# A change to a kernel

A Trainium2 kernel in Tile for eight cores. Each change is traced through the code before it is run; then its result is given, and at the end why.

## The inputs

From the reference program:

~~~python
D_MODEL = 2048
BATCH = 1
SEQ = 256
DEPTH = 1
N_HEADS_TOTAL = 16
HEAD_DIM = D_MODEL // N_HEADS_TOTAL
SWA_HEADS = 6
SWA_KV_HEADS = 2
SWA_GROUP = SWA_HEADS // SWA_KV_HEADS
WINDOW = 128
MOBA_HEADS = 4
MOBA_BLOCK = 256
MOBA_TOPK = 3
MOBA_Q_CHUNK = 64
DIFF_HEADS = 6
DIFF_QK_DIM = HEAD_DIM // 2
DIFF_V_DIM = HEAD_DIM
DIFF_Q_BLOCK = 128
MIX_WIDTH = (SWA_HEADS + MOBA_HEADS) * HEAD_DIM + DIFF_HEADS * DIFF_V_DIM
IN_SPLITS = (SWA_HEADS * HEAD_DIM, SWA_KV_HEADS * HEAD_DIM, SWA_KV_HEADS * HEAD_DIM,
             MOBA_HEADS * HEAD_DIM, MOBA_HEADS * HEAD_DIM, MOBA_HEADS * HEAD_DIM,
             DIFF_HEADS * 2 * DIFF_QK_DIM, DIFF_HEADS * 2 * DIFF_QK_DIM, DIFF_HEADS * DIFF_V_DIM)
IN_WIDTH = sum(IN_SPLITS)
IN_OFFSETS = tuple(int(o) for o in np.cumsum(IN_SPLITS)[:-1])
REL_BUCKETS = 32
REL_EXACT = REL_BUCKETS // 2
REL_MAX_DIST = 128
N_GROUPS = 4
EXPERTS_PER_GROUP = 8
N_EXPERTS = N_GROUPS * EXPERTS_PER_GROUP
TOP_E = 2
D_EXPERT = 512
def setup_float32(seed: int = 0) -> dict:
    key = jax.random.key(0)
    ks = jax.random.split(key, 24)
    def nrm(k, shape, scale):
        return jax.random.normal(k, shape, jnp.float32) * scale
    return {
        'x': nrm(ks[0], (BATCH, SEQ, D_MODEL), 1.0),
        'p': nrm(ks[1], (DEPTH, BATCH, SEQ, PLE_DIM), 1.0),
        'rel_bias': nrm(ks[2], (REL_BUCKETS, N_HEADS_TOTAL), 0.5),
        'g_final': 1.0 + nrm(ks[3], (D_MODEL,), 0.05),
        'g_mix': 1.0 + nrm(ks[4], (DEPTH, D_MODEL), 0.05),
        'w_in': nrm(ks[5], (DEPTH, D_MODEL, IN_WIDTH), D_MODEL ** -0.5),
        'swa_sinks': nrm(ks[6], (DEPTH, SWA_HEADS), 0.5),
        'lam_q1': nrm(ks[7], (DEPTH, DIFF_QK_DIM), 0.1),
        'lam_k1': nrm(ks[8], (DEPTH, DIFF_QK_DIM), 0.1),
        'lam_q2': nrm(ks[9], (DEPTH, DIFF_QK_DIM), 0.1),
        'lam_k2': nrm(ks[10], (DEPTH, DIFF_QK_DIM), 0.1),
        'diff_subln': 1.0 + nrm(ks[11], (DEPTH, DIFF_V_DIM), 0.05),
        'w_out': nrm(ks[12], (DEPTH, MIX_WIDTH, D_MODEL), MIX_WIDTH ** -0.5),
        'g_ffn': 1.0 + nrm(ks[13], (DEPTH, D_MODEL), 0.05),
        'w_group': nrm(ks[14], (DEPTH, D_MODEL, N_GROUPS), D_MODEL ** -0.5),
        'w_expert': nrm(ks[15], (DEPTH, D_MODEL, N_EXPERTS), D_MODEL ** -0.5),
        'w1': nrm(ks[16], (DEPTH, N_EXPERTS, D_MODEL, D_EXPERT), D_MODEL ** -0.5),
        'w3': nrm(ks[17], (DEPTH, N_EXPERTS, D_MODEL, D_EXPERT), D_MODEL ** -0.5),
        'w2': nrm(ks[18], (DEPTH, N_EXPERTS, D_EXPERT, D_MODEL), D_EXPERT ** -0.5),
        'g_ple': 1.0 + nrm(ks[19], (DEPTH, D_MODEL), 0.05),
        'w_ple_gate': nrm(ks[20], (DEPTH, D_MODEL, D_MODEL), D_MODEL ** -0.5),
        'w_ple_proj': nrm(ks[21], (DEPTH, PLE_DIM, D_MODEL), PLE_DIM ** -0.5),
    }
def setup_float32(seed=0):
    import zlib
    import numpy as np
    out = dict(_drawn_inputs(seed))
    spreads = {}
    factors = {'swa_sinks': 8.0, 'lam_q2': 4.545, 'lam_k2': 8.0, 'g_ple': 7.002}
    for name, (base, spread) in spreads.items():
        noise = np.random.default_rng([zlib.crc32(name.encode()), seed]).standard_normal(out[name].shape)
        drawn = base * np.exp(spread * noise) if base else spread * noise
        out[name] = __import__('jax').numpy.asarray(drawn.astype(out[name].dtype))
    for name, factor in factors.items():
        out[name] = (out[name] * factor).astype(out[name].dtype)
    return out
def setup_inputs():
    return {k: jnp.asarray(v).astype(jnp.bfloat16) for k, v in setup_float32(0).items()}
~~~

## The kernel

This version passes the check below. Parts that the changes do not touch are left out, as marked.

~~~python
from contextlib import ExitStack, contextmanager
import ml_dtypes
import numpy as np
from concourse import mybir
import concourse.bass as bass
from concourse.libnrt import PhysicalAddress, get_dma_mask_from_physical, logical_to_physical_core_id
A8 = ("core_a", "core_b", "hbm")
BF = mybir.dt.bfloat16
F32 = mybir.dt.float32
U32 = mybir.dt.uint32
AF = mybir.ActivationFunctionType
OP = mybir.AluOpType
AX = mybir.AxisListType
GROUPS = [list(range(8))]
KB = 1024
EPS = 1e-6
NEG = -1e30
C = 64
def input_shard_spec():
    return {
        "w1": (None, A8, None, None),
        "w3": (None, A8, None, None),
        "w2": (None, A8, None, None),
        "w_out": (None, None, A8),
        "w_ple_gate": (None, None, A8),
        "w_ple_proj": (None, None, A8),
        "w_group": (None, A8, None),
        "w_expert": (None, A8, None),
    }
def _bucket(n):
    n = np.maximum(n, 0)
    nf = np.maximum(n, 1).astype(np.float32)
    large = 16 + (np.log(nf / np.float32(16)) / np.float32(np.log(8.0)) * np.float32(16)).astype(np.int32)
    return np.where(n < 16, n, np.minimum(large, 31))
def _tables():
    ct = np.zeros((8, 128, 12), np.float32)
    for c in range(8):
        diff, swa = c >= 5, c < 3
        if diff:
            ct[c, :64, 0] = 64 ** -0.5
            ct[c, 64:, 1] = 64 ** -0.5
        else:
            ct[c, :, 0] = 128 ** -0.5
        ct[c, :, 2] = 1.0 if diff else 0.0
        ct[c, :, 3] = 0.0 if diff else 1.0
        ct[c, :, 4] = 0.8 if diff else 0.0
        ct[c, :, 5] = 1.0 if swa else 0.0
        ct[c, :, 6] = 0.0 if swa else NEG
        ct[c, :, 10] = c
        for t in range(2):
            ct[c, :, 8 + t] = t * 128 + np.arange(128) - 32 * c
    oh = np.zeros((2, 33, 384), np.float32)
    for kind in range(2):
        for m in range(384):
            dist = 255 - m
            ok = dist >= 0 and (kind == 0 or dist < 128)
            if ok:
                oh[kind, int(_bucket(np.array(dist))), m] = 1.0
            else:
                oh[kind, 32, m] = NEG
    cst = np.zeros((128, 448), np.float32)
    cst[:, 320:448] = np.eye(128)[::-1]
    cst[:, 0:128] = np.eye(128)
    cst[:, 128:256] = np.triu(np.ones((128, 128)), 1)
    cst[:, 256:320] = np.arange(64)[None]
    b = ml_dtypes.bfloat16
    return ct, oh.astype(b), cst.astype(b)
def kernel(tc, ins, outs):
    nc = tc.nc
    V, S, G, T = nc.vector, nc.scalar, nc.gpsimd, nc.tensor
# ... lines 71 to 77 left out
    dr = es.enter_context(tc.tile_pool(name="dr", bufs=1, space=bass.MemoryType.DRAM))
    nm = [0]
    def at(off, shape, dt, name):
        return sb.tile(shape, dt, name=name, offset=off)
    class Bump:
        def __init__(self, lo, hi):
            self.o, self.hi = lo, hi
        def __call__(self, shape, dt, name):
            n = int(np.prod(shape[1:])) * (2 if dt == BF else 4)
            o = self.o
            self.o += (n + 31) // 32 * 32
            assert self.o <= self.hi, (name, self.o, self.hi)
            return at(o, shape, dt, name)
    def bank(shape, name, dt=F32):
        return ps.tile(shape, dt, name=name, tag="b")
    keep = Bump(160 * KB, 179 * KB)
    early = Bump(179 * KB, 206 * KB)
    e3r = Bump(96 * KB, 128 * KB)
    w2r = Bump(128 * KB, 160 * KB)
    bulk_hist = []
    DEPTH = 3
    def bulk(out, in_, pace=DEPTH):
        i = nc.sync.dma_start(out=out, in_=in_)
        if len(bulk_hist) >= pace:
            tc.add_manual_dep(
                i.ins, bulk_hist[-pace].ins.name,
                mybir.DependencyInfo(mybir.DependencyClass.Sync, mybir.DependencyReason.DATA),
                reason="pace bulk loads",
            )
        if bulk_hist:
            tc.add_manual_dep(
                i.ins, bulk_hist[-1].ins.name,
                mybir.DependencyInfo(mybir.DependencyClass.NoSync, mybir.DependencyReason.DATA),
                reason="order bulk loads",
            )
        bulk_hist.append(i)
        return i
# ... lines 115 to 121 left out
    for t in range(2):
        bulk(x_sb[:, t, :], xv[:, t, :])
    pid = nc.sync.partition_id()
    pid_g = nc.gpsimd.partition_id()
    pid_v = nc.vector.partition_id()
    def ge(p, n):
        return (p + (8 - n)) // 8
    g3, g4, g5, g6, g7 = [ge(pid, n) for n in (3, 4, 5, 6, 7)]
    bnd = lambda e, hi: e.with_bounds(min_val=0, max_val=hi)
    snap = lambda e, hi: nc.sync.snap(bnd(e, hi), min_val=0, max_val=hi)
    q_off = snap(pid * 256 + g3 * 512 + g5 * 1024, 5120 - 256)
    k_off = snap(g3 * 1024 + g4 * 256 + g5 * 1536 + g6 * 256 + g7 * 256 + 768, 5120 - 256)
# ... lines 134 to 139 left out
    for k4 in range(4):
        for j, off in enumerate((q_off, k_off, v_off)):
            bulk(win[:, k4 * 4:k4 * 4 + 4, j * 256:j * 256 + 256], wv[:, k4 * 4:k4 * 4 + 4, bass.ds(off, 256)])
    wov = ins["w_out"][0].rearrange("(k p) n -> p k n", p=128)
    for k8 in range(2):
        bulk(wout[:, k8 * 8:k8 * 8 + 8, :], wov[:, k8 * 8:k8 * 8 + 8, :])
    cst = keep([128, 448], BF, "cst")
    S.dma_start(out=cst[:], in_=cst_d[:, :])
    g16 = early([16, 3, 128], BF, "g16")
    S.dma_start(out=g16[:, 0, :], in_=ins["g_mix"][0].rearrange("(k p) -> k p", p=128))
    oh = early([33, 384], BF, "oh")
    isw = nc.gpsimd.snap(bnd(1 - ge(pid_g, 3), 1), min_val=0, max_val=1)
    G.dma_start(out=oh[:], in_=oh_d[bass.ds(isw, 1)].rearrange("o p c -> p (o c)"))
    rb = keep([33, 2], BF, "rb")
    V.memset(rb[:], 1.0)
    G.dma_start(out=rb[0:32, :], in_=ins["rel_bias"][:, bass.ds(pid_g * 2, 2)])
    ct = keep([128, 12], F32, "ct")
    G.dma_start(out=ct[:], in_=ct_d[bass.ds(pid_g, 1)].rearrange("o p c -> p (o c)"))
    sinks = keep([128, 2], BF, "sinks")
    smin = nc.gpsimd.snap(bnd(pid_g * 2 - (ge(pid_g, 3) + ge(pid_g, 4) + ge(pid_g, 5) + ge(pid_g, 6) + ge(pid_g, 7)) * 2, 4), min_val=0, max_val=4)
    G.dma_start(out=sinks[:], in_=ins["swa_sinks"][0, bass.ds(smin, 2)].partition_broadcast(128))
    lamt = early([128, 4, 64], BF, "lamt")
    for i, n in enumerate(("lam_q1", "lam_k1", "lam_q2", "lam_k2")):
        G.dma_start(out=lamt[:, i, :], in_=ins[n][0].partition_broadcast(128))
    subg = keep([128, 1], BF, "subg")
    G.dma_start(out=subg[:], in_=ins["diff_subln"][0].rearrange("(p o) -> p o", o=1))
    for i, n in ((1, "g_ffn"), (2, "g_ple")):
        G.dma_start(out=g16[:, i, :], in_=ins[n][0].rearrange("(k p) -> k p", p=128))
    xsl_off = keep.o
    keep.o += 1024
    ident = cst[:, 0:128]
    tri = cst[:, 128:256]
    iotab = cst[:, 256:320]
    flip = cst[:, 320:448]
    onesb = keep([128, 128], BF, "onesb")
    V.memset(onesb[:], 1.0)
    onesf = early([128, 128], F32, "onesf")
    V.memset(onesf[:], 1.0)
    mhalf = keep([128, 4], F32, "mhalf")
    V.memset(mhalf[:], -0.5)
    warm = keep([128, 2], F32, "warm")
    S.activation(warm[:, 0:1], mhalf[:, 0:1], AF.Exp)
    identft = keep([128, 128], F32, "identf")
    V.tensor_copy(identft[:], ident)
    identf = identft[:]
    iotat = keep([128, 64], F32, "iotaf")
# ... lines 186 to 189 left out
    gmixf, gfff = gallf[:, 0, :], gallf[:, 1, :]
    def gvec(lo, hi):
        gtp = bank([128, 3, 16], "gtp0", BF)
        for i in range(lo, hi):
            T.transpose(gtp[:, i, :], g16[:, i, :], cst[0:16, 0:16])
        V.tensor_copy(gall[:, lo:hi, :], gtp[:, lo:hi, :])
        V.tensor_copy(gallf[:, lo:hi, :], gall[:, lo:hi, :])
    gvec(0, 1)
    def rsqrt(out, in_, n, name):
        V.tensor_scalar(out, in_, 1.0 / n, EPS, OP.mult, OP.add)
        G.tensor_tensor(out, out, mhalf[:, 0:out.shape[1]], OP.pow)
    for k4 in range(4):
        tp = bank([128, 4, 256], "tp", BF)
        for t in range(2):
            for kk in range(4):
                T.transpose(tp[:, kk, t * 128:t * 128 + 128], x_sb[:, t, (k4 * 4 + kk) * 128:(k4 * 4 + kk) * 128 + 128], ident)
        if k4 % 2 == 0:
            V.tensor_tensor(
                xT[:, k4 * 4:k4 * 4 + 4, :], tp[:],
                gmix[:, k4 * 4:k4 * 4 + 4].unsqueeze(2).to_broadcast([128, 4, 256]), OP.mult)
        else:
            for kk in range(4):
                S.activation(xT[:, k4 * 4 + kk, :], tp[:, kk, :], AF.Copy, scale=gmixf[:, k4 * 4 + kk:k4 * 4 + kk + 1])
    bps = bank([2, 384], "bps")
    T.matmul(bps[:], rb[:], oh[:], start=True, stop=True)
    brow = early([2, 384], BF, "brow")
    V.tensor_copy(brow[:], bps[:])
    bdram = dr.tile([2, 384], BF, name="bdram")
    G.dma_start(out=bdram[:], in_=brow[:])
    Bt = early([128, 2, 256], BF, "Bt")
    bap = bdram[:]
    G.dma_start(out=Bt[:], in_=bass.AP(tensor=bap.tensor, offset=bap.offset, ap=[[1, 128], [384, 2], [1, 256]]))
    wr = keep([128, 2, 36], BF, "wr")
    G.dma_start(out=wr[:, :, 0:4], in_=ins["w_group"][0].rearrange("(k p) n -> p k n", p=128))
    G.dma_start(out=wr[:, :, 4:36], in_=ins["w_expert"][0].rearrange("(k p) n -> p k n", p=128))
# ... lines 225 to 228 left out
    for t in range(2):
        S.activation(junkx[:], x_sb[:, t, :], AF.Square, accum_out=ssx[:, t:t + 1])
    rsqrt(rsx[:], ssx[:], 2048, "rsx")
    qp, kp, vp = bank([128, 2, 256], "qp"), bank([128, 2, 256], "kp"), bank([128, 2, 256], "vp")
    def proj(k4):
        for j, dst in ((0, qp), (1, kp)):
            for h in range(2):
                for k in range(k4 * 4, k4 * 4 + 4):
                    T.matmul(dst[:, h, :], win[:, k, j * 256 + h * 128:j * 256 + h * 128 + 128], xT[:, k, :],
                             start=(k == 0 and h == 0), stop=(k == 15), skip_group_check=True)
        for t in range(2):
            for k in range(k4 * 4, k4 * 4 + 4):
                T.matmul(vp[:, t, :], xT[:, k, t * 128:t * 128 + 128], win[:, k, 512:768],
                         start=(k == 0 and t == 0), stop=(k == 15), skip_group_check=True)
# ... lines 243 to 279 left out
    for t in range(2):
        n = 128 * (t + 1)
        for h in range(2):
# ... lines 283 to 289 left out
            P = early([128, 2, n], BF, f"P{t}{h}")
# ... lines 291 to 306 left out
    def gather(dsts):
        with tc.collective(replica_groups=GROUPS, shared_outs=dsts, sems=len(dsts)) as cc:
            def send(i, src):
                inc = cc.remote_dma_broadcast_einops(dsts[i], src, remote_sem=cc.sems[i], repeat="R p f -> S p R f")
                cc.wait_inc(cc.sems[i], inc, acquire=[dsts[i]])
            yield send
    def warmup(n, src, name):
        wt = bank([128, 256], "warm")
        for i in range(n):
            T.matmul(wt[:], ident, src, start=True, stop=True)
    hc = lambda ap: ap.rearrange("p (h c) -> p h c", h=2)
    yall = yallt
    with gather([yall[:, t] for t in range(2)]) as send:
        for t in range(2):
# ... lines 321 to 323 left out
            for h in range(2):
                P = Pt[t, h]
# ... lines 326 to 329 left out
                aT = tmp([128, 2, n], BF, f"aT{t}{h}")
                (S.copy if h == 0 else V.tensor_copy)(aT[:], ap[:])
                aTs.append(aT)
            V.tensor_tensor(hc(esk[:, o4]), hc(nmx[:, o4]), sk[:].unsqueeze(2).to_broadcast([128, 2, 2]), OP.add)
            S.activation(esk[:, o4], esk[:, o4], AF.Exp)
            V.tensor_tensor(sums[:, o4], sums[:, o4], esk[:, o4], OP.add)
            V.reciprocal(rc[:, o4], sums[:, o4])
            V.tensor_scalar(hc(rc[:, o4])[:, :, 1], hc(rc[:, o4])[:, :, 1], nlam[:, 0:1], None, OP.mult)
            pv = bank([128, 2, 2, 128], "pv")
            for h in range(2):
# ... lines 340 to 342 left out
            for h in range(2):
                o = t * 4 + h * 2
                i = t * 2 + h
                V.tensor_scalar(yf[:, i, :], pv[:, h, 1, :], rc[:, o + 1:o + 2], None, OP.mult)
                V.scalar_tensor_tensor(yf[:, i, :], pv[:, h, 0, :], rc[:, o:o + 1], yf[:, i, :], OP.mult, OP.add)
                S.activation(junk[:, 0:128], yf[:, i, :], AF.Square, accum_out=ssy[:, i:i + 1])
            i2 = slice(t * 2, t * 2 + 2)
            rsqrt(fy[:, i2], ssy[:, i2], 128, "fy")
            V.tensor_scalar(fy[:, i2], fy[:, i2], ct[:, 2:3], ct[:, 3:4], OP.mult, OP.add)
            V.tensor_tensor(yn[:, i2, :], yf[:, i2, :], fy[:, i2].unsqueeze(2).to_broadcast([128, 2, 128]), OP.mult)
            ytp = bank([128, 2, 128], "ytp", BF)
            for h in range(2):
                T.transpose(ytp[:, h, :], yn[:, t * 2 + h, :], ident)
            S.activation(ysend[:, t, :], ytp[:].rearrange("p a b -> p (a b)"), AF.Copy, scale=gs[:, 0:1])
            send(t, ysend[:, t, :])
# ... lines 358 to 360 left out
    hT = keep([128, 2, 256], F32, "hT")
    hall = at(179 * KB, [128, 2, 8, 166], F32, "hall")
    with gather([hall[:, t] for t in range(2)]) as send:
        for t in range(2):
            hp = bank([128, 256], "hp")
# ... lines 366 to 369 left out
            S.copy(hsend[:, t, 0:128].bitcast(BF), hs[:, t, :])
            S.activation(junk[:, 0:256], hs[:, t, :], AF.Square, accum_out=hsend[:, t, 164:165])
            htp = bank([128, 2, 128], "htp")
            for dt_ in range(2):
# ... lines 374 to 383 left out
def _moe(s):
    tc, nc, ins, outs = s["tc"], s["nc"], s["ins"], s["outs"]
    V, S, G, T = s["V"], s["S"], s["G"], s["T"]
    at, Bump, bank, bulk, gather, rsqrt = s["at"], s["Bump"], s["bank"], s["bulk"], s["gather"], s["rsqrt"]
    ident, identf, tri, onesb, junk, iota, iotab = s["ident"], s["identf"], s["tri"], s["onesb"], s["junk"], s["iotat"], s["iotab"]
    pid_v, hall, ct = s["pid_v"], s["hall"], s["ct"]
    gff, gfff, gpl, gplf = s["gff"], s["gfff"], s["gpl"], s["gallf"][:, 2, :]
    keep, mhalf = s["keep"], s["mhalf"]
    e1r = Bump(32 * KB, 64 * KB)
    e2r = Bump(64 * KB, 96 * KB)
    late = Bump(179 * KB, 206 * KB)
    w1s = [at(e * 32 * KB, [128, 16, 512], BF, f"w1_{e}") for e in range(4)]
    w3s = [at(e * 32 * KB + 16 * KB, [128, 16, 512], BF, f"w3_{e}") for e in range(4)]
    WB = (512, 512, 512, 256, 256)
    DB = (0, 512, 1024, 1536, 1792)
    NB = len(WB)
    w2c = [at(o * KB, [128, 4, 4, w], BF, f"w2_{j}") for j, (o, w) in enumerate(zip((128, 144, 0, 16, 24), WB))]
    w1v = ins["w1"][0].rearrange("e (k p) f -> e p k f", p=128)
    w3v = ins["w3"][0].rearrange("e (k p) f -> e p k f", p=128)
    w2v = ins["w2"][0].rearrange("e (k p) d -> e p k d", p=128)
    for e in range(4):
        for t, v in ((w1s[e], w1v), (w3s[e], w3v)):
            for q in range(4):
                bulk(t[:, q * 4:q * 4 + 4, :], v[e, :, q * 4:q * 4 + 4, :])
    w2m = ins["w2"][0].rearrange("e (k p) d -> p (e k) d", p=128)
    def load_w2(j):
        w = WB[j]
        n = 512 // w if j < NB - 1 else 1
        for e in range(0, 4, n):
            bulk(w2c[j][:, e:e + n, :, :].rearrange("p e k d -> p (e k) d"), w2m[:, e * 4:e * 4 + n * 4, DB[j]:DB[j] + w],
                 3 if j < NB - 1 else (3, 4, 4, 5)[e])
    new = keep
    hallb = hall[:, :, :, 0:128].bitcast(BF)
    late.o += 10624
    sm = new([128, 2, 37], F32, "sm")
    for t in range(2):
        V.tensor_reduce(sm[:, t, :], hall[:, t, :, 128:165].rearrange("p r n -> p n r"), AX.X, OP.add)
    rs = new([128, 2], F32, "rs")
    rsqrt(rs[:], sm[:, :, 36], 2048, "rs")
    u = late([128, 2, 8, 256], BF, "u")
    for t in range(2):
        S.activation(u[:, t], hallb[:, t], AF.Copy, scale=rs[:, t:t + 1])
    lg = new([128, 2, 36], F32, "lg")
    V.tensor_tensor(lg[:], sm[:, :, 0:36], rs[:].unsqueeze(2).to_broadcast([128, 2, 36]), OP.mult)
    gl = new([128, 2, 8], F32, "gl")
    V.memset(gl[:], -3e38)
# ... lines 430 to 456 left out
    A = new([128, 2, 32], BF, "Amat")
    V.tensor_tensor(A[:], oh1[:, :, 0, :], oh1[:, :, 1, :], OP.add)
    spin = bank([128, 256], "spin")
    for i in range(36):
        T.matmul(spin[:], onesb[:], hallb[:, 0, i % 8, :], start=True, stop=True)
    pp = bank([128, 2, 32], "posp")
    T.matmul(pp[:, 0, :], tri, A[:, 0, :], start=True, stop=True)
    T.matmul(pp[:, 1, :], onesb[:], A[:, 0, :], start=True, stop=False)
    T.matmul(pp[:, 1, :], tri, A[:, 1, :], start=False, stop=True)
    pl = new([128, 2, 4], F32, "pl")
    lo = pid_v * 4
    V.scalar_tensor_tensor(pl[:], A[:, :, bass.ds(lo, 4)], -1000.0, pp[:, :, bass.ds(lo, 4)], OP.mult, OP.add)
    V.tensor_scalar(pl[:], pl[:], 1000.0, None, OP.add)
    D = new([128, 2, 4, C], BF, "D")
    for t in range(2):
        V.tensor_tensor(D[:, t], iota[:].unsqueeze(1).to_broadcast([128, 4, C]), pl[:, t, :].unsqueeze(2).to_broadcast([128, 4, C]), OP.is_equal)
    cnt = bank([128, 32], "cnt")
    for t in range(2):
        T.matmul(cnt[:], onesb[:], A[:, t, :], start=(t == 0), stop=(t == 1))
    most = new([128, 1], F32, "most")
    V.tensor_reduce(most[:], cnt[:, bass.ds(lo, 4)], AX.X, OP.max)
    over = new([128, 2], mybir.dt.int32, "over")
    V.tensor_scalar(over[:, 0:1], most[:], float(-C), 0.0, OP.add, OP.max)
    V.tensor_copy(over[:, 1:2], ct[:, 10:11])
    xg = late([128, 16, 4 * C], BF, "xg")
    uf = u[:].rearrange("p t r d -> p t (r d)")
    for k2 in range(8):
# ... lines 484 to 488 left out
        if k2 % 2 == 0:
            V.tensor_tensor(xg[:, k2 * 2:k2 * 2 + 2, :], xp[:], gff[:, k2 * 2:k2 * 2 + 2].unsqueeze(2).to_broadcast([128, 2, 256]), OP.mult)
        else:
            for kk in range(2):
                S.activation(xg[:, k2 * 2 + kk, :], xp[:, kk, :], AF.Copy, scale=gfff[:, k2 * 2 + kk:k2 * 2 + kk + 1])
# ... lines 494 to 496 left out
    gw = new([128, 2], F32, "gw")
    V.tensor_reduce(gw[:], gd[:], AX.X, OP.add)
    V.reciprocal(gw[:], gw[:])
    e2 = new([128, 2], F32, "e2")
    V.tensor_tensor(e2[:], et[:, :, 1], et[:, :, 0], OP.subtract)
    S.activation(e2[:], e2[:], AF.Exp)
    w12 = new([128, 2, 2], F32, "w12")
    V.tensor_scalar(w12[:, :, 0], e2[:], 1.0, None, OP.add)
    V.reciprocal(w12[:, :, 0], w12[:, :, 0])
    V.tensor_tensor(w12[:, :, 0], w12[:, :, 0], gw[:], OP.mult)
    V.tensor_tensor(w12[:, :, 1], w12[:, :, 0], e2[:], OP.mult)
    gl4 = new([128, 2, 4], F32, "gl4")
    for t in range(2):
        V.tensor_scalar(gl4[:, t], oh1[:, t, 0, bass.ds(lo, 4)], w12[:, t, 0:1], None, OP.mult)
        V.scalar_tensor_tensor(gl4[:, t], oh1[:, t, 1, bass.ds(lo, 4)], w12[:, t, 1:2], gl4[:, t], OP.mult, OP.add)
    Gm = new([128, 2, 4, C], BF, "Gm")
    for t in range(2):
        V.tensor_tensor(Gm[:, t], D[:, t], gl4[:, t].unsqueeze(2).to_broadcast([128, 4, C]), OP.mult)
    wg = at(179 * KB, [128, 16, 256], BF, "wg")
    wgs = e2r([128, 16, 256], BF, "wgs")
    gfin = e2r([128, 256], BF, "gfin")
    wgv = ins["w_ple_gate"][0].rearrange("(k p) n -> p k n", p=128)
    def load_wg(lo, hi, pace=3):
        bulk(wg[:, lo:hi, :], wgv[:, lo:hi, :], pace)
    def scale_wg(lo, hi):
        for k in range(lo, hi, 4):
            V.tensor_tensor(wgs[:, k:k + 2, :], wg[:, k:k + 2, :], gpl[:, k:k + 2].unsqueeze(2).to_broadcast([128, 2, 256]), OP.mult)
            for i in range(k + 2, k + 4):
                S.activation(wgs[:, i, :], wg[:, i, :], AF.Copy, scale=gplf[:, i:i + 1])
    for j in range(2):
        load_w2(j)
    load_wg(0, 8)
    load_w2(2)
    for j in range(3, NB):
        load_w2(j)
    load_wg(8, 12, 5)
    load_wg(12, 16, 4)
    bulk(gfin[:], ins["g_final"][bass.ds(s["pid"] * 256, 256)].partition_broadcast(128), 3)
    pT = e2r([128, 2, 256], BF, "pT")
    ple_in = []
    def load_ple():
        pn = at(32 * KB, [128, 2, 256], BF, "pn")
        wpp = at(33 * KB, [128, 2, 256], BF, "wpp")
        nc.sync.dma_start(out=pn[:], in_=ins["p"][0, 0].rearrange("(t p) d -> p t d", p=128))
        nc.sync.dma_start(out=wpp[:], in_=ins["w_ple_proj"][0].rearrange("(k p) n -> p k n", p=128))
        ple_in.extend((pn, wpp))
    def ple_a():
        pn = ple_in[0]
        ptp = bank([128, 2, 256], "ptp", BF)
        for k in range(2):
            for t in range(2):
                T.transpose(ptp[:, k, t * 128:t * 128 + 128], pn[:, t, k * 128:k * 128 + 128], ident)
        V.tensor_scalar(pT[:], ptp[:], 0.5, None, OP.mult)
    def ple_b():
        prp = bank([128, 2, 256], "prp")
        hnp.append(prp)
        for t in range(2):
            for k in range(2):
                T.matmul(prp[:, t, :], pT[:, k, t * 128:t * 128 + 128], ple_in[1][:, k, :], start=(k == 0), stop=(k == 1))
# ... lines 556 to 559 left out
    for e in range(4):
# ... lines 561 to 571 left out
        if e == 0:
            GT = new([128, 2, 256], BF, "GT")
            gp = bank([128, 2, 256], "gp", BF)
            for pr in range(2):
                for t in range(2):
                    T.transpose(gp[:, pr, t * 128:t * 128 + 128], Gm[:, t, pr * 2:pr * 2 + 2, :].rearrange("p e c -> p (e c)"), ident)
            V.tensor_copy(GT[:], gp[:])
            sel = new([128, 2, 32], BF, "sel")
            for t in range(2):
                V.tensor_scalar(sel[:, t, :], iota[:, 0:32], ct[:, 8 + t:9 + t], None, OP.is_equal)
            hob = bank([128, 16, 32], "hob")
            for k in range(16):
# ... lines 584 to 588 left out
    ENG = mybir.EngineType
# ... lines 590 to 592 left out
    with tc.If(full > 0, preferred_fallthrough_block=True, label="over"):
        XC = 192
        ra = Bump(96 * KB, 128 * KB)
        rb_ = Bump(32 * KB, 44 * KB)
        wf = ra([128, 4, 2048], BF, "wf")
        xo = ra([128, 16, XC], BF, "xo")
# ... lines 599 to 605 left out
        V.memset(yx[:], 0.0)
        with tc.For_i(0, 4, 1) as e:
            for t in range(2):
                for r in range(3):
                    V.tensor_scalar(Do[:, t, r * 64:r * 64 + 64], iota[:], float(C + r * 64), pl[:, t, bass.ds(e, 1)], OP.add, OP.is_equal)
                V.tensor_scalar(Go[:, t, :], Do[:, t, :], gl4[:, t, bass.ds(e, 1)], None, OP.mult)
            gpo = bank([96, 2, 256], "gpo", BF)
            for i in range(2):
                for t in range(2):
                    T.transpose(gpo[:, i, t * 128:t * 128 + 128], Go[:, t, i * 96:i * 96 + 96], ident)
            V.tensor_copy(GTo[:], gpo[:])
            with tc.For_i(0, 16, 1) as k:
                xq = bank([128, XC], "xq")
                for t in range(2):
                    T.matmul(xq[:], uf[:, t, bass.ds(k * 128, 128)], Do[:, t, :], start=(t == 0), stop=(t == 1))
                V.tensor_scalar(xo[:, bass.ds(k, 1), :].rearrange("p o c -> p (o c)"), xq[:], gfff[:, bass.ds(k, 1)], None, OP.mult)
            with tc.For_i(0, 4, 1) as f:
                pq = [bank([128, XC], f"pq{i}") for i in range(2)]
                for i, src in enumerate((w1v, w3v)):
                    S.dma_start(out=w13[i], in_=src[bass.ds(e, 1), :, :, bass.ds(f * 128, 128)].rearrange("o p k f -> p (o k) f"))
                    for k in range(16):
# ... lines 627 to 630 left out
            S.dma_start(out=wf[:], in_=w2v[bass.ds(e, 1)].rearrange("o p k f -> p (o k) f"))
            with tc.For_i(0, 2048, 512) as d:
                for i in range(2):
                    po = bank([96, 512], "po")
                    for f in range(4):
                        T.matmul(po[:], hdo[:, f, i * 96:i * 96 + 96], wf[:, f, bass.ds(d, 512)], start=(f == 0), stop=(f == 3))
                    V.tensor_copy(oo[:, i, bass.ds(d, 512)], po[:])
            with tc.For_i(0, 16, 1) as d:
                py = bank([128, 256], "py")
                for i in range(2):
                    T.matmul(py[:], oo[:, i, bass.ds(d * 128, 128)], GTo[:, i, :], start=(i == 0), stop=(i == 1))
                yd = yx[:, bass.ds(d, 1), :].rearrange("p o c -> p (o c)")
                V.tensor_tensor(yd, yd, py[:], OP.add)
    ND = [w // 128 for w in WB]
    og = [e1r([128, 2, 512], BF, f"og{i}") for i in range(2)]
    yT = [e1r([128, 8, n, 32], BF, f"yT{i}") for i, n in enumerate(ND)]
    rec = [e1r([128, 8, n * 32], BF, f"rec{i}") for i, n in enumerate(ND)]
    fall = e2r([128, 2, 8, 256], BF, "fall")
    G.memset(fall[:], 0.0)
    fs = e2r([128, 2, 256], BF, "fs")
    hb2 = [e1r([128, n * 32], BF, f"hb2_{i}") for i, n in enumerate(ND)]
    H2 = e1r([128, 8, 8, 64], BF, "H2")
    GR = [slice(d // 256, (d + w) // 256) for d, w in zip(DB, WB)]
    late2 = Bump(188 * KB, 206 * KB)
    sqs = [late2([128, w // 256, 8, 64], BF, f"sqs{i}") for i, w in enumerate(WB)]
    s2p = bank([128, 2], "s2p")
    gtp = [bank([128, 256], f"gtp{t}") for t in range(2)]
    def down(j):
        w = WB[j]
        o = og[j % 2]
        for pr in range(2):
            op_ = bank([128, w], "op_")
            for i in range(2):
                e = pr * 2 + i
                for f in range(4):
                    T.matmul(op_[i * 64:i * 64 + 64, :], hd[:, f, e, :], w2c[j][:, e, f, :], start=(f == 0), stop=(f == 3), skip_group_check=True)
            (S.copy if pr else V.tensor_copy)(o[:, pr, 0:w], op_[:])
        for d2 in range(ND[j] // 2):
            yp = [bank([128, 2, 128], f"yp{i}") for i in range(2)]
            for pr in range(2):
                for i in range(2):
                    for dd in range(2):
                        d = d2 * 2 + dd
                        T.matmul(yp[i][:, dd, :], o[:, pr, d * 128:d * 128 + 128], GT[:, pr, i * 128:i * 128 + 128],
                                 start=(pr == 0 and dd == 0), stop=(pr == 1), skip_group_check=True)
            for i in range(2):
                (S.copy if i else V.tensor_copy)(
                    yT[j][:, i * 4:i * 4 + 4, d2 * 2:d2 * 2 + 2, :].rearrange("p s d t -> p d s t"),
                    yp[i][:].rearrange("p d (s t) -> p d s t", s=4))
    def total(j):
        n = ND[j]
        k0 = DB[j] // 128
        sp = bank([128, n * 32], "sump")
        T.matmul(sp[:], ident, ho[:, k0:k0 + n, :].rearrange("p k t -> p (k t)"), start=True, stop=False)
        for r in range(8):
            T.matmul(sp[:], ident, rec[j][:, r, :], start=False, stop=(r == 7))
        for g in range(n // 2):
            V.tensor_copy(hb2[j][:, g * 64:g * 64 + 64].rearrange("p (t k) -> p k t", k=2), sp[:, g * 64:g * 64 + 64].rearrange("p (k t) -> p k t", k=2))
    cols = lambda ap, t, half: ap[:, t * 4:t * 4 + 4, half:64:2].rearrange("p r t -> p (r t)")
    def squares(j):
        n, gr = ND[j], GR[j]
        sq = sqs[j][:, 0:n // 2]
        for i in range(2):
            r = slice(i * 4, i * 4 + 4)
            if i or j == 3:
                V.tensor_tensor(sq[:, :, r, :], H2[:, gr, r, :], H2[:, gr, r, :], OP.mult)
            else:
                S.activation(sq[:, :, r, :], H2[:, gr, r, :], AF.Square)
    def stats(j, t):
        sq = sqs[j]
        for dd in range(ND[j]):
            k = DB[j] // 128 + dd
            T.matmul(s2p[:, t:t + 1], cols(sq[:, dd // 2], t, k % 2), onesb[:, 0:1],
                     start=(k == 0 and t == 0), stop=(k == 15), skip_group_check=True)
    def gate_mm(j, t):
        for dd in range(ND[j]):
            k = DB[j] // 128 + dd
            T.matmul(gtp[t][:], cols(H2[:, k // 2], t, k % 2), wgs[:, k, :],
                     start=(k == 0), stop=(k == 15), skip_group_check=True)
    def gate(j):
        squares(j)
        for t in range(2):
            gate_mm(j, t)
    h2o = e2r([128, 2, 256], BF, "h2o")
    h3 = e2r([128, 2, 256], F32, "h3")
    rs2 = new([128, 2], F32, "rs2")
    own = new([128, 2], F32, "own")
    ssl = new([128, 2, 2], F32, "ssl")
    V.memset(ssl[:], 0.0)
    ssa = new([128, 2, 8, 2], F32, "ssa")
    V.memset(ssa[:], 0.0)
    hnp = [None, None]
    def last_gate(j):
        squares(j)
        V.tensor_copy(h2o[:], H2[:, bass.ds(pid_v, 1), :, :].rearrange("p o r (t k) -> p (o k) (r t)", k=2))
        for t in range(2):
            stats(j, t)
        V.tensor_scalar(rs2[:], s2p[:], 4.0 / 2048, 4 * EPS, OP.mult, OP.add)
        for t in range(2):
            G.tensor_tensor(rs2[:, t:t + 1], rs2[:, t:t + 1], mhalf[:, 0:1], OP.pow)
        for t in range(2):
            gate_mm(j, t)
        ple_b()
        for t in range(2):
            hnp[t] = bank([128, 256], f"hnp{t}", BF)
            for k in range(2):
                T.transpose(hnp[t][:, k * 128:k * 128 + 128], h2o[:, k, t * 128:t * 128 + 128], ident)
        for t in range(2):
            S.activation(h3[:, t], gtp[t][:], AF.Tanh, scale=rs2[:, t:t + 1])
        def gated(t):
            V.scalar_tensor_tensor(h3[:, t], h3[:, t], 1.0, hnp[2][:, t], OP.add, OP.mult)
        def plus(t):
            V.tensor_tensor(h3[:, t], h3[:, t], hnp[t][:], OP.add)
            S.activation(junk[:, 0:256], h3[:, t], AF.Square, accum_out=ssl[:, t, 0:1])
        def gain(t):
            V.tensor_tensor(fs[:, t, :], h3[:, t], gfin[:], OP.mult)
        for t in range(2):
            if t == 0:
                gated(0)
                plus(0)
                gated(1)
            else:
                plus(1)
            gain(t)
            collect(t)
        for t in range(2):
            V.tensor_scalar(own[:, t:t + 1], ssl[:, t, 0:1], 1.0 / 2048, EPS, OP.mult, OP.add)
    with tc.collective(replica_groups=GROUPS, shared_outs=[r[:] for r in rec] + [H2[:, g] for g in range(8)] + [fall[:, t] for t in range(2)] + [ssa[:, t] for t in range(2)], sems=NB + 12) as cc:
        def a2a(j):
            with tc.If(full_g > 0):
                for d in range(ND[j]):
                    yd = yT[j][:, :, d, :]
                    G.tensor_tensor(yd, yd, yx[:, DB[j] // 128 + d, :].rearrange("p (s t) -> p s t", s=8), OP.add)
            inc = cc.remote_dma_broadcast_einops(rec[j][:], yT[j][:].rearrange("p s d t -> p s (d t)"), remote_sem=cc.sems[j], rearrange="R P S F -> S P R F")
            cc.wait_inc(cc.sems[j], inc, acquire=[rec[j][:]])
        def gat(j):
            for g in range(GR[j].start, GR[j].stop):
                i = g - GR[j].start
                inc = cc.remote_dma_broadcast_einops(H2[:, g], hb2[j][:, i * 64:i * 64 + 64], remote_sem=cc.sems[NB + g], repeat="R p x -> S p R x")
                cc.wait_inc(cc.sems[NB + g], inc, acquire=[H2[:, g]])
        def collect(t):
            for arm in tc.SwitchCoreId([mybir.EngineType.Pool]):
                rank = arm.logical % 8
                first = arm.logical - rank
                phys = [logical_to_physical_core_id(first + r, arm.node_id_4 & 1, trn_type="TRN2") for r in range(8)]
                assert phys[rank] == arm.pa.phys
                to = PhysicalAddress.from_phys(phys[0])
                masks = [get_dma_mask_from_physical(p, phys[0]) for p in phys]
                for dst, src in ((ssa, ssl), (fall, fs)):
                    sem = cc.sems[NB + (8 if dst is fall else 10) + t]
                    if rank:
                        cc.remote_dma(dst[:, t, rank, :], src[:, t, :], remote_sem=sem, pid=to.pnc, routing_id=to.rid, dma_engine_mask=masks[rank])
                    else:
                        cc.wait_inc(sem, sum(bin(m).count("1") for m in masks[1:]), acquire=[dst[:, t]])
        down(0), a2a(0)
        down(1), a2a(1), total(0), gat(0)
        scale_wg(0, 8)
        down(2), a2a(2), total(1), gat(1)
        down(3), a2a(3)
        gate(0)
        stats(0, 0), stats(0, 1)
        down(4), a2a(4)
        load_ple()
        total(2), gat(2)
        gate(1)
        scale_wg(8, 12)
        total(3), gat(3)
        stats(1, 0), stats(1, 1)
        total(4), gat(4)
        scale_wg(12, 16)
        ple_a()
        gate(2)
        gate(3)
        stats(2, 0), stats(2, 1)
        stats(3, 0), stats(3, 1)
        last_gate(4)
    ssf = new([128, 2], F32, "ssf")
    rsf = new([128, 2], F32, "rsf")
    r3 = Bump(96 * KB, 128 * KB)
    ob = r3([128, 2, 2048], BF, "ob")
    def rstd(t):
        V.tensor_reduce(ssf[:, t:t + 1], ssa[:, t, 1:8, 0:1].rearrange("p r o -> p o r"), AX.X, OP.add)
        V.scalar_tensor_tensor(ssf[:, t:t + 1], ssf[:, t:t + 1], 1.0 / 2048, own[:, t:t + 1], OP.mult, OP.add)
        G.tensor_tensor(rsf[:, t:t + 1], ssf[:, t:t + 1], mhalf[:, 0:1], OP.pow)
    def store(t, lo, hi):
        a = max(lo, 1)
        if lo == 0:
            if t == 0:
                V.tensor_scalar(ob[:, t, 0:256], fs[:, t, :], rsf[:, t:t + 1], None, OP.mult)
            else:
                S.activation(ob[:, t, 0:256], fs[:, t, :], AF.Copy, scale=rsf[:, t:t + 1])
        if hi > a:
            V.tensor_scalar(ob[:, t, a * 256:hi * 256].rearrange("p (r d) -> p r d", d=256), fall[:, t, a:hi, :], rsf[:, t:t + 1], None, OP.mult)
        nc.sync.dma_start(out=outs[0][0, t * 128:t * 128 + 128, lo * 256:hi * 256], in_=ob[:, t, lo * 256:hi * 256])
    with tc.If(core == 0):
        rstd(0), store(0, 0, 1), store(0, 1, 4), rstd(1), store(0, 4, 8), store(1, 0, 4), store(1, 4, 8)
    order.close()
~~~

## The check

Each version is built for the chip and then run in the instruction-level simulator with its race detector on. The run must end, and the outputs must be finite and agree with the reference within bounds. A version can fail by a data race, a semaphore race, a deadlock, NaN or inf, wrong values, a read of memory that it has not written, or a refusal by the build. The simulator fills memory that was never written with NaN and refuses most reads of bytes that still belong to an earlier tile. Tile gives a tile its slot at its first write; tiles of one tag take their slots in the order in which the code first writes them, while other ready work may be reordered; a deadlock over slots is found when the kernel is built.

## Change 1, to the kernel above

~~~diff
--- before.py
+++ after.py
@@ -33,7 +33,7 @@
     large = 16 + (np.log(nf / np.float32(16)) / np.float32(np.log(8.0)) * np.float32(16)).astype(np.int32)
     return np.where(n < 16, n, np.minimum(large, 31))
 def _tables():
-    ct = np.zeros((8, 128, 12), np.float32)
+    ct = np.zeros((8, 128, 16), np.float32)
     for c in range(8):
         diff, swa = c >= 5, c < 3
         if diff:
@@ -47,6 +47,7 @@
         ct[c, :, 5] = 1.0 if swa else 0.0
         ct[c, :, 6] = 0.0 if swa else NEG
         ct[c, :, 10] = c
+        ct[c, np.arange(128), 12 + np.arange(128) // 32] = 1.0
         for t in range(2):
             ct[c, :, 8 + t] = t * 128 + np.arange(128) - 32 * c
     oh = np.zeros((2, 33, 384), np.float32)
@@ -153,7 +154,7 @@
     rb = keep([33, 2], BF, "rb")
     V.memset(rb[:], 1.0)
     G.dma_start(out=rb[0:32, :], in_=ins["rel_bias"][:, bass.ds(pid_g * 2, 2)])
-    ct = keep([128, 12], F32, "ct")
+    ct = keep([128, 16], F32, "ct")
     G.dma_start(out=ct[:], in_=ct_d[bass.ds(pid_g, 1)].rearrange("o p c -> p (o c)"))
     sinks = keep([128, 2], BF, "sinks")
     smin = nc.gpsimd.snap(bnd(pid_g * 2 - (ge(pid_g, 3) + ge(pid_g, 4) + ge(pid_g, 5) + ge(pid_g, 6) + ge(pid_g, 7)) * 2, 4), min_val=0, max_val=4)
@@ -408,10 +409,9 @@
     w2m = ins["w2"][0].rearrange("e (k p) d -> p (e k) d", p=128)
     def load_w2(j):
         w = WB[j]
-        n = 512 // w if j < NB - 1 else 1
+        n = 512 // w
         for e in range(0, 4, n):
-            bulk(w2c[j][:, e:e + n, :, :].rearrange("p e k d -> p (e k) d"), w2m[:, e * 4:e * 4 + n * 4, DB[j]:DB[j] + w],
-                 3 if j < NB - 1 else (3, 4, 4, 5)[e])
+            bulk(w2c[j][:, e:e + n, :, :].rearrange("p e k d -> p (e k) d"), w2m[:, e * 4:e * 4 + n * 4, DB[j]:DB[j] + w])
     new = keep
     hallb = hall[:, :, :, 0:128].bitcast(BF)
     late.o += 10624
@@ -516,8 +516,8 @@
     wgs = e2r([128, 16, 256], BF, "wgs")
     gfin = e2r([128, 256], BF, "gfin")
     wgv = ins["w_ple_gate"][0].rearrange("(k p) n -> p k n", p=128)
-    def load_wg(lo, hi, pace=3):
-        bulk(wg[:, lo:hi, :], wgv[:, lo:hi, :], pace)
+    def load_wg(lo, hi):
+        bulk(wg[:, lo:hi, :], wgv[:, lo:hi, :])
     def scale_wg(lo, hi):
         for k in range(lo, hi, 4):
             V.tensor_tensor(wgs[:, k:k + 2, :], wg[:, k:k + 2, :], gpl[:, k:k + 2].unsqueeze(2).to_broadcast([128, 2, 256]), OP.mult)
@@ -529,8 +529,8 @@
     load_w2(2)
     for j in range(3, NB):
         load_w2(j)
-    load_wg(8, 12, 5)
-    load_wg(12, 16, 4)
+    load_wg(8, 12)
+    load_wg(12, 16)
     bulk(gfin[:], ins["g_final"][bass.ds(s["pid"] * 256, 256)].partition_broadcast(128), 3)
     pT = e2r([128, 2, 256], BF, "pT")
     ple_in = []
@@ -651,9 +651,15 @@
     hb2 = [e1r([128, n * 32], BF, f"hb2_{i}") for i, n in enumerate(ND)]
     H2 = e1r([128, 8, 8, 64], BF, "H2")
     GR = [slice(d // 256, (d + w) // 256) for d, w in zip(DB, WB)]
-    late2 = Bump(188 * KB, 206 * KB)
-    sqs = [late2([128, w // 256, 8, 64], BF, f"sqs{i}") for i, w in enumerate(WB)]
-    s2p = bank([128, 2], "s2p")
+    late2 = Bump(188 * KB, 197 * KB)
+    sqo = [late2([128, n * 32], BF, f"sqo{i}") for i, n in enumerate(ND)]
+    s2p = bank([128, 32], "s2p")
+    e32 = late2([128, 32], F32, "e32")
+    j32 = late2([128, 32], F32, "j32")
+    V.tensor_reduce(e32[:], ident.rearrange("p (q t) -> p t q", q=4), AX.X, OP.add)
+    rsl = new([128, 2], F32, "rsl")
+    V.memset(rsl[:], 0.0)
+    rsa = new([128, 8, 2], F32, "rsa")
     gtp = [bank([128, 256], f"gtp{t}") for t in range(2)]
     def down(j):
         w = WB[j]
@@ -687,33 +693,28 @@
         for g in range(n // 2):
             V.tensor_copy(hb2[j][:, g * 64:g * 64 + 64].rearrange("p (t k) -> p k t", k=2), sp[:, g * 64:g * 64 + 64].rearrange("p (k t) -> p k t", k=2))
     cols = lambda ap, t, half: ap[:, t * 4:t * 4 + 4, half:64:2].rearrange("p r t -> p (r t)")
-    def squares(j):
-        n, gr = ND[j], GR[j]
-        sq = sqs[j][:, 0:n // 2]
-        for i in range(2):
-            r = slice(i * 4, i * 4 + 4)
-            if i or j == 3:
-                V.tensor_tensor(sq[:, :, r, :], H2[:, gr, r, :], H2[:, gr, r, :], OP.mult)
-            else:
-                S.activation(sq[:, :, r, :], H2[:, gr, r, :], AF.Square)
-    def stats(j, t):
-        sq = sqs[j]
+    def stats(j):
+        V.tensor_tensor(sqo[j][:], hb2[j][:], hb2[j][:], OP.mult)
         for dd in range(ND[j]):
             k = DB[j] // 128 + dd
-            T.matmul(s2p[:, t:t + 1], cols(sq[:, dd // 2], t, k % 2), onesb[:, 0:1],
-                     start=(k == 0 and t == 0), stop=(k == 15), skip_group_check=True)
+            c = dd // 2 * 64 + dd % 2
+            T.matmul(s2p[:], onesb[:], sqo[j][:, c:c + 63:2],
+                     start=(k == 0), stop=(k == 15), skip_group_check=True)
+    def send_stats():
+        V.scalar_tensor_tensor(j32[:], s2p[:], 4.0 / 2048, e32[:], OP.mult, OP.mult, accum_out=rsl[:, 0:1])
+        G.tensor_scalar(rsl[:, 0:1], rsl[:, 0:1], 4 * EPS, -0.5, OP.add, OP.pow)
     def gate_mm(j, t):
         for dd in range(ND[j]):
             k = DB[j] // 128 + dd
             T.matmul(gtp[t][:], cols(H2[:, k // 2], t, k % 2), wgs[:, k, :],
                      start=(k == 0), stop=(k == 15), skip_group_check=True)
     def gate(j):
-        squares(j)
         for t in range(2):
             gate_mm(j, t)
     h2o = e2r([128, 2, 256], BF, "h2o")
     h3 = e2r([128, 2, 256], F32, "h3")
     rs2 = new([128, 2], F32, "rs2")
+    pick = new([128, 4], F32, "pick")
     own = new([128, 2], F32, "own")
     ssl = new([128, 2, 2], F32, "ssl")
     V.memset(ssl[:], 0.0)
@@ -721,15 +722,11 @@
     V.memset(ssa[:], 0.0)
     hnp = [None, None]
     def last_gate(j):
-        squares(j)
         V.tensor_copy(h2o[:], H2[:, bass.ds(pid_v, 1), :, :].rearrange("p o r (t k) -> p (o k) (r t)", k=2))
         for t in range(2):
-            stats(j, t)
-        V.tensor_scalar(rs2[:], s2p[:], 4.0 / 2048, 4 * EPS, OP.mult, OP.add)
-        for t in range(2):
-            G.tensor_tensor(rs2[:, t:t + 1], rs2[:, t:t + 1], mhalf[:, 0:1], OP.pow)
-        for t in range(2):
             gate_mm(j, t)
+        for t in range(2):
+            V.scalar_tensor_tensor(pick[:], rsa[:, t * 4:t * 4 + 4, 0], 1.0, ct[:, 12:16], OP.mult, OP.mult, accum_out=rs2[:, t:t + 1])
         ple_b()
         for t in range(2):
             hnp[t] = bank([128, 256], f"hnp{t}", BF)
@@ -755,7 +752,7 @@
             collect(t)
         for t in range(2):
             V.tensor_scalar(own[:, t:t + 1], ssl[:, t, 0:1], 1.0 / 2048, EPS, OP.mult, OP.add)
-    with tc.collective(replica_groups=GROUPS, shared_outs=[r[:] for r in rec] + [H2[:, g] for g in range(8)] + [fall[:, t] for t in range(2)] + [ssa[:, t] for t in range(2)], sems=NB + 12) as cc:
+    with tc.collective(replica_groups=GROUPS, shared_outs=[r[:] for r in rec] + [H2[:, g] for g in range(8)] + [fall[:, t] for t in range(2)] + [ssa[:, t] for t in range(2)] + [rsa[:]], sems=NB + 13) as cc:
         def a2a(j):
             with tc.If(full_g > 0):
                 for d in range(ND[j]):
@@ -788,21 +785,22 @@
         down(2), a2a(2), total(1), gat(1)
         down(3), a2a(3)
         gate(0)
-        stats(0, 0), stats(0, 1)
+        stats(0)
         down(4), a2a(4)
         load_ple()
         total(2), gat(2)
         gate(1)
         scale_wg(8, 12)
         total(3), gat(3)
-        stats(1, 0), stats(1, 1)
+        stats(1), stats(2)
         total(4), gat(4)
+        stats(3), stats(4), send_stats()
+        inc = cc.remote_dma_broadcast_einops(rsa[:], rsl[:], remote_sem=cc.sems[NB + 12], repeat="R p x -> S p R x")
+        cc.wait_inc(cc.sems[NB + 12], inc, acquire=[rsa[:]])
         scale_wg(12, 16)
         ple_a()
         gate(2)
         gate(3)
-        stats(2, 0), stats(2, 1)
-        stats(3, 0), stats(3, 1)
         last_gate(4)
     ssf = new([128, 2], F32, "ssf")
     rsf = new([128, 2], F32, "rsf")
~~~

### Trace

1. The hunks, in order.
   - `_tables`: `ct` widens from 12 to 16 columns, and columns 12..15 get a one-hot of `p // 32`.
   - The `ct` tile becomes [128, 16] F32.
   - `load_w2`: `n = 512 // w` for every j, and the default pace.
   - `load_wg` loses its pace argument.
   - `late2` becomes 188..197 KB. `sqs` gives way to `sqo`, `e32` and `j32`. `s2p` becomes [128, 32]. `rsl` and `rsa` are new in `keep`.
   - `squares` is removed, `stats(j)` is rewritten and `send_stats` is added.
   - `pick` is new, and `last_gate` computes `rs2` from `rsa`.
   - The collective gains `rsa[:]` and a 13th semaphore beyond NB. The calls are reordered and a broadcast is added after `send_stats()`.

2. Tables. `ct[c, np.arange(128), 12 + np.arange(128) // 32] = 1.0` sets (0,12), (31,12), (32,13), (64,14) and (127,15). The highest column is 15 of 16. The load `ct_d[bass.ds(pid_g, 1)]` fills all 16 columns if `ct_d` follows the array's shape; its declaration is left out. In `keep` a row of 48 bytes was already rounded to 64, and the new row is 64, so later offsets do not shift.

3. Loads. For j=4, w=256 and n=2, so e=0 and 2. Each trip moves `w2c[4][:, e:e+2]` as (e k)=8 rows against `w2m[:, e*4:e*4+8, 1792:2048]`. Both sides are [128, 8, 256], and the two trips cover all four experts. Can pace 3 close a cycle? `bulk` only adds edges to earlier bulk loads, already ordered on SP by the NoSync edges. Each earlier load waits on tiles whose readers need loads issued earlier still. No edge points forward, so no cycle forms.

4. Space at `late2`. It starts at 192512. `sqo` takes 256·3 + 128·2 = 1024 bytes, ending at 193536; `e32` ends at 193664 and `j32` at 193792. The limit is 197 KB = 201728. Which older tile lies there? `hall` spans 183296 to 193920, while `u` starts at 193920 and `wg` ends at 191488. Of these, only `hall` is overlapped. Its printed readers (the `sm` reduce, `u`, `spin`) stand earlier in the code than `V.tensor_reduce(e32[:], ...)`, and Tile releases a tile after its accessors. `wg` already takes other bytes of `hall` before this point.

5. `keep` grows by `rsl` 32, `rsa` 64 and `pick` 32, 128 bytes in all. The total cannot be formed, as several allocations are left out.

6. `e32`. `ident.rearrange("p (q t) -> p t q", q=4)` reduced over q gives ident[p, t] + ident[p, 32+t] + ident[p, 64+t] + ident[p, 96+t], which is 1 exactly when p % 32 == t. The output is F32 [128, 32], fully written before `send_stats`.

7. `stats`. `hb2[j]` holds (t k) inside each 64-column group: column g·64 + t·2 + k. For j=0, dd=0 gives c=0 and columns 0..62 by 2, which is k=0; dd=1 gives c=1. dd=3 gives c=65, and slice 65:128:2 has 32 columns ending at 127, the last of 128. For j=4, dd=1 gives k=15 and slice 1:64:2 of 64. Each slice holds this core's 32 tokens for one 128-row block. The matmul is [128,128] ones against [128,32], giving [128,32], so every partition holds the column sum.

8. PSUM groups. The call order is stats 0, 1, 2, 3, 4, so k runs 0 to 15: `start` only at k=0 and `stop` at 15. `s2p` is alone in its bank, and the Trainium skill's PSUM page says a first matmul clears the bits of its whole bank, which here touches nobody else. Does the tag order change? First writes remain `gtp0`, `gtp1` in `gate(0)`, then `s2p` in `stats(0)`. The last read of `s2p` moves forward from `last_gate` to `send_stats`, so its slot is freed sooner. The demand for banks does not rise.

9. Producers. `hb2[j]` is written in `total(j)`. stats(0) comes after total(0); stats(1) and stats(2) follow total(1) and total(2); stats(3) and stats(4) follow total(3) and total(4). Each `sqo[j]` is written once and then read by PE. Removing `squares` takes away VectorE and ScalarE readers of `H2`; does PE still wait? `gate_mm` reads `H2` itself, and `cc.wait_inc(..., acquire=[H2[:, g]])` names those bytes, so the dependency stands.

10. `send_stats`. VectorE reads one PSUM input (`s2p`) and one SBUF input (`e32`), which the skill's PSUM page allows. The product with the mask leaves one term per partition, ss[p % 32]·4/2048. The printed lines do not define the reduction of `accum_out` on this instruction; if it is a sum, `rsl[:, 0]` is that term. Then `G.tensor_scalar` adds 4·EPS and raises to -0.5, on SBUF only, as GpSimd requires. The old formula was the same, with the same 4. Pow as the second scalar operation on GpSimd differs from the old `tensor_tensor` pow; the Trainium skill does not say whether that form is refused. Column 1 of `rsl` is zero from the memset, so the source is fully written.

11. Broadcast. `rsl[:]` is [128,2] and `rsa[:]` [128,8,2], the same pattern as `hb2` slice [128,64] to `H2[:, g]` [128,8,64]. Semaphore index NB+12 is the last of NB+13. Earlier uses are 0..NB-1, NB..NB+7, NB+8, 9 and NB+10, 11, so nothing shares it. `rsa` is in `shared_outs`; all eight slots are filled by eight senders before the acquire ends. Could the send hang? It needs `total(4)`, PE, VectorE and Pool work, and through the totals the peers' `a2a` sends; every core writes the same order, and these sends, like those that earlier Pool waits need, stand before that point everywhere.

12. `last_gate`. For t=1 and p=70: `rsa[70, 4:8, 0]` times the mask of column 14 picks r=6, whose partition 70 holds token 70 % 32 = 6. `cols` flattens (r t), so partition 70 of tile 1 is r=6, token 6. They agree. Partition 0 picks r=0 token 0, and 127 picks r=7 token 31. `pick` is overwritten between trips on VectorE and is not read. Both inputs start at partition 0. `rs2` columns 0 and 1 are written before the Tanh reads them.

13. Weighing. No certain fault appears. The riskiest new access is the read of `rsa` in `last_gate`, closed by `cc.wait_inc(cc.sems[NB + 12], inc, acquire=[rsa[:]])` on an unshared semaphore. What remains open is the accumulator's reduction, the GpSimd pow form and 128 bytes of `keep`. The forecast is a pass.

Verdict before the run: it passes the check (chance of passing: 80 in 100).

### Result

The version was refused by the build.

~~~text
AssertionError: tensor_scalar on nc.gpsimd: op0=add and op1=pow must each be one of bypass, add, subtract, mult, max, min, is_equal, is_gt, is_ge, is_le, is_lt, the Pool engine's TENSOR_SCALAR op set (neuron-cc: NCC_IXCG966 "Instruction engine check failed (Pool)"; a bit-vector op pair is a Vector-engine-only form there, NCC_IBIR766). not_equal and the bit-vector ops run on nc.vector.tensor_scalar; divide, pow, mod and abs_max on neither engine's tensor_scalar
~~~

## Trying a fix

Step 10 of the trace left this form open, and the message settles it: in `send_stats`, `G.tensor_scalar` has op0=add and op1=pow, and pow is in neither engine's `tensor_scalar` set. A repair must add `4 * EPS` first and then raise to -0.5 through `G.tensor_tensor` with `mhalf`.

~~~diff
--- before.py
+++ after.py
@@ -703,5 +703,6 @@
     def send_stats():
         V.scalar_tensor_tensor(j32[:], s2p[:], 4.0 / 2048, e32[:], OP.mult, OP.mult, accum_out=rsl[:, 0:1])
-        G.tensor_scalar(rsl[:, 0:1], rsl[:, 0:1], 4 * EPS, -0.5, OP.add, OP.pow)
+        V.tensor_scalar(rsl[:, 0:1], rsl[:, 0:1], 4 * EPS, None, OP.add)
+        G.tensor_tensor(rsl[:, 0:1], rsl[:, 0:1], mhalf[:, 0:1], OP.pow)
     def gate_mm(j, t):
         for dd in range(ND[j]):
~~~

Both forms already stand in the kernel: a one-operation `V.tensor_scalar` with `OP.add`, and the pow through `mhalf` in `rsqrt`. Nothing is allocated, and Tile orders accumulator output, add, pow and broadcast through `rsl`. The refusal stopped the build early, so the sum in `accum_out` of `scalar_tensor_tensor`, the 128 bytes more in `keep` and the new broadcast remain untested. The index arithmetic holds, so a pass is likely. Chance of passing: 83 in 100.

The patched version passed the check.

The patched version passes, so both instructions build here and the untested `accum_out` form, `keep` total and broadcast held in the check; it was not run on a chip. The patch cures the fault for the check and gives up only the fused add and pow. "A repair must" is too strong: the message bars pow only from `tensor_scalar`, so any accepted way to take the power would answer it, and the add need not be on VectorE, as the message's Pool set holds add. No other printed `tensor_scalar` uses pow.

## Why change 1 failed

The rule is the build's: both operations of a `tensor_scalar` must belong to the set of the engine that it is issued on, whatever the operands and the order. The code before the change kept to it: `rsqrt`, the `rs2` lines and `rstd` each did their scaling and adding on VectorE and left the power to `G.tensor_tensor`, with the exponent read from `mhalf`, a tile filled with -0.5.

On a chip. The build refuses this version, so no program exists and nothing reaches a chip.

The trace in hindsight. Step 10 reached the line and noted that "Pow as the second scalar operation on GpSimd differs from the old `tensor_tensor` pow", then left it open. Step 13 carried it as an open point under a forecast of a pass.

The printed code gave a warning. Every pow printed in the kernel before the change is a `G.tensor_tensor` against `mhalf`: in `rsqrt`, for `rs2` and in `rstd`. A tile of -0.5 is kept for it, although a scalar operand would have been shorter. The exact set is known only from the message.

Step 12's last pair mixes the two tiles: partition 0 picks r=0 only for t=0 (for t=1 it picks r=4), and partition 127 picks r=7 only for t=1 (for t=0 it picks r=3). The mapping itself is right. The patched version passed, so the `accum_out` reduction and the `keep` total, also left open, stopped nothing in the check.

To carry over. When a change moves an operation into a `tensor_scalar`, alone or fused with another, check that it belongs to that instruction's set on the engine that it is issued on; a pow accepted in `tensor_tensor` does not show it. A constant tile used as the second operand where a scalar would be shorter is a hint that the scalar form may be refused.
